# Residual update at the sublayer boundary: chunks 4 to 7 of the new residual are formed in PSUM, consumed there by ScalarE and VectorE, and copied back to `h` by ScalarE; the VectorE order around it is retuned

A Trainium2 kernel in raw Bass, reviewed for correctness before it was run.

## The reference

~~~python
import numpy as np
import jax
import jax.numpy as jnp
from jax import lax
D_MODEL = 1024
BATCH = 1
SEQ = 512
DEPTH = 4
N_MIXERS = 3
HEAD_DIM = 64
N_HEADS = D_MODEL // HEAD_DIM
Q_BLOCK = 128
NSA_KV_GROUPS = 4
NSA_CMP_LEN = 32
NSA_CMP_STRIDE = 16
NSA_CMP_HIDDEN = 256
NSA_SEL_LEN = 64
NSA_TOP_N = 16
NSA_WINDOW = 512
NSA_IN_DIM = N_HEADS * HEAD_DIM + 6 * NSA_KV_GROUPS * HEAD_DIM + 3 * N_HEADS
SB_IN_DIM = 3 * N_HEADS * HEAD_DIM
SWA_KV_HEADS = 2
SWA_WINDOW = 128
SWA_IN_DIM = (N_HEADS + 2 * SWA_KV_HEADS) * HEAD_DIM
D_FF = 2816
CONV_WIDTH = 3
RMS_EPS = 1e-6
NEG_INF = -1e30
SEL_FORCE = 1e4
N_NSA_LAYERS = (DEPTH + 2) // 3
N_SB_LAYERS = (DEPTH + 1) // 3
N_SWA_LAYERS = DEPTH // 3
kernel_name = "hybrid_nsa_stickbreak_swasink_convffn"
def rms_norm(x, g):
    x32 = x.astype(jnp.float32)
    y = x32 * lax.rsqrt(jnp.mean(x32 * x32, axis=-1, keepdims=True) + RMS_EPS)
    return (y * g.astype(jnp.float32)).astype(x.dtype)
def alibi_slopes(n_heads):
    return jnp.asarray(2.0 ** (-8.0 * np.arange(1, n_heads + 1) / n_heads), dtype=jnp.float32)
def masked_softmax(s, mask, axis):
    s = jnp.where(mask, s, NEG_INF)
    m = jnp.max(s, axis=axis, keepdims=True)
    e = jnp.where(mask, jnp.exp(s - m), 0.0)
    return e / jnp.maximum(jnp.sum(e, axis=axis, keepdims=True), 1e-30)
def nsa_mixer(h, w_in, cmp_pos, cmp_w1, cmp_w2, w_out):
    B, S, _ = h.shape
    H, G, dh = N_HEADS, NSA_KV_GROUPS, HEAD_DIM
    R = H // G
    W = NSA_WINDOW
    n_q = S // Q_BLOCK
    f32 = jnp.float32
    scale = dh ** -0.5
    hd, kd = H * dh, G * dh
    cuts = [hd + c * kd for c in range(7)]
    q, k_cmp, v_cmp, k_sel, v_sel, k_win, v_win, g_logit = jnp.split(h @ w_in, cuts, axis=-1)
    n_cmp = (S - NSA_CMP_LEN) // NSA_CMP_STRIDE + 1
    cmp_start = np.arange(n_cmp) * NSA_CMP_STRIDE
    cmp_idx = cmp_start[:, None] + np.arange(NSA_CMP_LEN)[None, :]
    def compress(u, c):
        blocks = u.reshape(B, S, G, dh)[:, cmp_idx] + cmp_pos[c][None, None, :, None, :]
        flat = blocks.transpose(0, 1, 3, 2, 4).reshape(B, n_cmp, G, NSA_CMP_LEN * dh)
        return jax.nn.silu(flat @ cmp_w1[c]) @ cmp_w2[c]
    ck = compress(k_cmp, 0)
    cv = compress(v_cmp, 1)
    cmp_end = jnp.asarray(cmp_idx[:, -1], dtype=jnp.int32)
    n_sel = S // NSA_SEL_LEN
    sel_start = np.arange(n_sel) * NSA_SEL_LEN
    overlap = (cmp_start[:, None] < sel_start[None, :] + NSA_SEL_LEN) & (cmp_start[:, None] + NSA_CMP_LEN > sel_start[None, :])
    sel_map = jnp.asarray(overlap.astype(np.float32))
    n_top = min(NSA_TOP_N, n_sel)
    ks_blk = k_sel.reshape(B, n_sel, NSA_SEL_LEN, G, dh).transpose(0, 3, 1, 2, 4)
    vs_blk = v_sel.reshape(B, n_sel, NSA_SEL_LEN, G, dh).transpose(0, 3, 1, 2, 4)
    b_ix = jnp.arange(B)[:, None, None, None]
    g_ix = jnp.arange(G)[None, :, None, None]
    pad = ((0, 0), (W, 0), (0, 0), (0, 0))
    kw_pad = jnp.pad(k_win.reshape(B, S, G, dh), pad)
    vw_pad = jnp.pad(v_win.reshape(B, S, G, dh), pad)
    gates = jax.nn.sigmoid(g_logit.astype(f32)).astype(h.dtype)
    gates = gates.reshape(B, n_q, Q_BLOCK, G, R, 3).transpose(1, 0, 2, 3, 4, 5)
    qb_all = q.reshape(B, n_q, Q_BLOCK, G, R, dh).transpose(1, 0, 2, 3, 4, 5)
    slopes = alibi_slopes(H).reshape(G, R)
    def block(args):
        qb, gb, i = args
        t = i * Q_BLOCK + jnp.arange(Q_BLOCK)
        dist_c = (t[:, None] - cmp_end[None, :]).astype(f32)
        s_c = jnp.einsum('btgrd,bngd->bgrtn', qb, ck).astype(f32) * scale - slopes[:, :, None, None] * dist_c
        p_cmp = masked_softmax(s_c, dist_c >= 0, -1)
        o_cmp = jnp.einsum('bgrtn,bngd->btgrd', p_cmp.astype(cv.dtype), cv)
        imp = jnp.einsum('bgrtn,nj->bgtj', p_cmp, sel_map)
        blk = jnp.arange(n_sel)[None, :]
        cur = (t // NSA_SEL_LEN)[:, None]
        forced = (blk == 0) | (blk == cur) | (blk == cur - 1)
        causal_blk = blk * NSA_SEL_LEN <= t[:, None]
        imp = jnp.where(forced, SEL_FORCE, jnp.where(causal_blk, imp, NEG_INF))
        _, sel_idx = lax.top_k(imp, n_top)
        kg = ks_blk[b_ix, g_ix, sel_idx]
        vg = vs_blk[b_ix, g_ix, sel_idx]
        key_pos = sel_idx[..., None] * NSA_SEL_LEN + jnp.arange(NSA_SEL_LEN)
        dist_s = (t[None, None, :, None, None] - key_pos).astype(f32)
        s_s = jnp.einsum('btgrd,bgtnld->bgrtnl', qb, kg).astype(f32) * scale
        s_s = s_s - slopes[None, :, :, None, None, None] * dist_s[:, :, None]
        p_s = masked_softmax(s_s, (dist_s >= 0)[:, :, None], (-2, -1))
        o_sel = jnp.einsum('bgrtnl,bgtnld->btgrd', p_s.astype(vg.dtype), vg)
        kw = lax.dynamic_slice_in_dim(kw_pad, i * Q_BLOCK, W + Q_BLOCK, axis=1)
        vw = lax.dynamic_slice_in_dim(vw_pad, i * Q_BLOCK, W + Q_BLOCK, axis=1)
        s_pos = i * Q_BLOCK - W + jnp.arange(W + Q_BLOCK)
        dist_w = (t[:, None] - s_pos[None, :]).astype(f32)
        mask_w = (dist_w >= 0) & (dist_w < W) & (s_pos[None, :] >= 0)
        s_w = jnp.einsum('btgrd,blgd->bgrtl', qb, kw).astype(f32) * scale - slopes[:, :, None, None] * dist_w
        p_w = masked_softmax(s_w, mask_w, -1)
        o_win = jnp.einsum('bgrtl,blgd->btgrd', p_w.astype(vw.dtype), vw)
        return gb[..., 0:1] * o_cmp + gb[..., 1:2] * o_sel + gb[..., 2:3] * o_win
    out = lax.map(block, (qb_all, gates, jnp.arange(n_q)))
    out = out.transpose(1, 0, 2, 3, 4, 5).reshape(B, S, hd)
    return out @ w_out
def stick_breaking_mixer(h, w_in, w_out):
    B, S, _ = h.shape
    H, dh = N_HEADS, HEAD_DIM
    n_q = S // Q_BLOCK
    scale = dh ** -0.5
    q, k, v = jnp.split(h @ w_in, 3, axis=-1)
    qb_all = q.reshape(B, n_q, Q_BLOCK, H, dh).transpose(1, 0, 3, 2, 4)
    k = k.reshape(B, S, H, dh)
    v = v.reshape(B, S, H, dh)
    s_pos = jnp.arange(S)
    def block(args):
        qb, i = args
        t = i * Q_BLOCK + jnp.arange(Q_BLOCK)
        z = jnp.einsum('bhtd,bshd->bhts', qb, k).astype(jnp.float32) * scale
        mask = s_pos[None, :] < t[:, None]
        log_1m = jnp.where(mask, jax.nn.log_sigmoid(-z), 0.0)
        log_a = jax.nn.log_sigmoid(z) + lax.cumsum(log_1m, axis=3, reverse=True) - log_1m
        a = jnp.where(mask, jnp.exp(log_a), 0.0)
        return jnp.einsum('bhts,bshd->bthd', a.astype(v.dtype), v)
    out = lax.map(block, (qb_all, jnp.arange(n_q)))
    out = out.transpose(1, 0, 2, 3, 4).reshape(B, S, H * dh)
    return out @ w_out
def swa_sink_mixer(h, w_in, sinks, w_out):
    B, S, _ = h.shape
    H, G, dh = N_HEADS, SWA_KV_HEADS, HEAD_DIM
    R = H // G
    W = SWA_WINDOW
    n_q = S // Q_BLOCK
    f32 = jnp.float32
    scale = dh ** -0.5
    q, k, v = jnp.split(h @ w_in, [H * dh, H * dh + G * dh], axis=-1)
    qb_all = q.reshape(B, n_q, Q_BLOCK, G, R, dh).transpose(1, 0, 2, 3, 4, 5)
    pad = ((0, 0), (W, 0), (0, 0), (0, 0))
    k_pad = jnp.pad(k.reshape(B, S, G, dh), pad)
    v_pad = jnp.pad(v.reshape(B, S, G, dh), pad)
    slopes = alibi_slopes(H).reshape(G, R)
    sink = sinks.astype(f32).reshape(G, R)[None, :, :, None, None]
    def block(args):
        qb, i = args
        t = i * Q_BLOCK + jnp.arange(Q_BLOCK)
        kw = lax.dynamic_slice_in_dim(k_pad, i * Q_BLOCK, W + Q_BLOCK, axis=1)
        vw = lax.dynamic_slice_in_dim(v_pad, i * Q_BLOCK, W + Q_BLOCK, axis=1)
        s_pos = i * Q_BLOCK - W + jnp.arange(W + Q_BLOCK)
        dist = (t[:, None] - s_pos[None, :]).astype(f32)
        mask = (dist >= 0) & (dist < W) & (s_pos[None, :] >= 0)
        s = jnp.einsum('btgrd,blgd->bgrtl', qb, kw).astype(f32) * scale - slopes[:, :, None, None] * dist
        s = jnp.where(mask, s, NEG_INF)
        m = jnp.maximum(jnp.max(s, axis=-1, keepdims=True), sink)
        e = jnp.where(mask, jnp.exp(s - m), 0.0)
        p = e / (jnp.sum(e, axis=-1, keepdims=True) + jnp.exp(sink - m))
        return jnp.einsum('bgrtl,blgd->btgrd', p.astype(vw.dtype), vw)
    out = lax.map(block, (qb_all, jnp.arange(n_q)))
    out = out.transpose(1, 0, 2, 3, 4, 5).reshape(B, S, H * dh)
    return out @ w_out
def conv_ffn(h, w_up, conv_w, conv_b, w_down):
    u = h @ w_up
    C = u.shape[-1]
    u = lax.conv_general_dilated(
        u, conv_w[:, None, :].astype(u.dtype), window_strides=(1,),
        padding=[(CONV_WIDTH - 1, 0)], dimension_numbers=('NWC', 'WIO', 'NWC'),
        feature_group_count=C) + conv_b
    gate, val = jnp.split(u, 2, axis=-1)
    return (jax.nn.silu(gate) * val) @ w_down
def setup_inputs(seed: int = 0) -> dict:
    key = jax.random.key(seed)
    ks = jax.random.split(key, 20)
    f32 = jnp.float32
    hd = N_HEADS * HEAD_DIM
    def nrm(k, shape, fan_in):
        return jax.random.normal(k, shape, f32) * fan_in ** -0.5
    return {
        'x': jax.random.normal(ks[0], (BATCH, SEQ, D_MODEL), f32),
        'norm_g': 1.0 + 0.1 * jax.random.normal(ks[1], (DEPTH, 4, D_MODEL), f32),
        'nsa_w_in': nrm(ks[2], (N_NSA_LAYERS, D_MODEL, NSA_IN_DIM), D_MODEL),
        'nsa_cmp_pos': 0.1 * jax.random.normal(ks[3], (N_NSA_LAYERS, 2, NSA_CMP_LEN, HEAD_DIM), f32),
        'nsa_cmp_w1': nrm(ks[4], (N_NSA_LAYERS, 2, NSA_CMP_LEN * HEAD_DIM, NSA_CMP_HIDDEN), NSA_CMP_LEN * HEAD_DIM),
        'nsa_cmp_w2': nrm(ks[5], (N_NSA_LAYERS, 2, NSA_CMP_HIDDEN, HEAD_DIM), NSA_CMP_HIDDEN),
        'nsa_w_out': nrm(ks[6], (N_NSA_LAYERS, hd, D_MODEL), hd),
        'sb_w_in': nrm(ks[7], (N_SB_LAYERS, D_MODEL, SB_IN_DIM), D_MODEL),
        'sb_w_out': nrm(ks[8], (N_SB_LAYERS, hd, D_MODEL), hd),
        'swa_w_in': nrm(ks[9], (N_SWA_LAYERS, D_MODEL, SWA_IN_DIM), D_MODEL),
        'swa_sinks': 0.5 * jax.random.normal(ks[10], (N_SWA_LAYERS, N_HEADS), f32),
        'swa_w_out': nrm(ks[11], (N_SWA_LAYERS, hd, D_MODEL), hd),
        'ffn_w_up': nrm(ks[12], (DEPTH, D_MODEL, 2 * D_FF), D_MODEL),
        'ffn_conv_w': nrm(ks[13], (DEPTH, CONV_WIDTH, 2 * D_FF), CONV_WIDTH),
        'ffn_conv_b': 0.02 * jax.random.normal(ks[14], (DEPTH, 2 * D_FF), f32),
        'ffn_w_down': nrm(ks[15], (DEPTH, D_FF, D_MODEL), D_FF),
    }
def reference(x, norm_g, nsa_w_in, nsa_cmp_pos, nsa_cmp_w1, nsa_cmp_w2, nsa_w_out,
              sb_w_in, sb_w_out, swa_w_in, swa_sinks, swa_w_out,
              ffn_w_up, ffn_conv_w, ffn_conv_b, ffn_w_down):
    h = x
    for layer in range(DEPTH):
        kind, j = layer % N_MIXERS, layer // N_MIXERS
        u = rms_norm(h, norm_g[layer, 0])
        if kind == 0:
            u = nsa_mixer(u, nsa_w_in[j], nsa_cmp_pos[j], nsa_cmp_w1[j], nsa_cmp_w2[j], nsa_w_out[j])
        elif kind == 1:
            u = stick_breaking_mixer(u, sb_w_in[j], sb_w_out[j])
        else:
            u = swa_sink_mixer(u, swa_w_in[j], swa_sinks[j], swa_w_out[j])
        h = h + rms_norm(u, norm_g[layer, 1])
        u = conv_ffn(rms_norm(h, norm_g[layer, 2]), ffn_w_up[layer], ffn_conv_w[layer], ffn_conv_b[layer], ffn_w_down[layer])
        h = h + rms_norm(u, norm_g[layer, 3])
    return h
_drawn_inputs = setup_inputs
def setup_inputs(seed=0):
    import zlib
    import numpy as np
    out = dict(_drawn_inputs(seed))
    spreads = {}
    factors = {}
    for name, (base, spread) in spreads.items():
        noise = np.random.default_rng([zlib.crc32(name.encode()), seed]).standard_normal(out[name].shape)
        drawn = base * np.exp(spread * noise) if base else spread * noise
        out[name] = jnp.asarray(drawn.astype(out[name].dtype))
    for name, factor in factors.items():
        out[name] = (out[name] * factor).astype(out[name].dtype)
    return out
~~~

## The kernel before

This version passed the check below.

Parts that the change does not touch are left out, as marked.

~~~python
from contextlib import ExitStack
import numpy as np
import concourse.bass as bass
from concourse import mybir
F32 = mybir.dt.float32
F32R = mybir.dt.float32r
ALU = mybir.AluOpType
ACT = mybir.ActivationFunctionType
AX_X = mybir.AxisListType.X
P = 128
D = 1024
T = 512
DC = D // P
TC = T // P
TH = T // 2
DEPTH = 4
H = 16
DH = 64
G = 4
R = H // G
SG = 2
DFF = 2816
FC = DFF // P
CMP_LEN, CMP_STRIDE, CMP_HID = 32, 16, 256
N_CMP = (T - CMP_LEN) // CMP_STRIDE + 1
NB = 32
EPS = 1e-6
SCALE = DH ** -0.5
LN_EXP = "natural_log_exp_and_others"
OM_FREE = 2
RING = 4
AHEAD = 3
UP_PANELS = FC // 2
UP_UNITS = 4 * UP_PANELS
DOWN_UNITS = FC
OUT_UNITS = 2 * DC // 2
KIND = ["nsa", "sb", "swa", "nsa"]
MIX_PANELS = {"nsa": 8, "sb": 6, "swa": 3}
MIX_READS = {"nsa": [(1, 0), (1, 0), (0, 1), (1, 0), (1, 1), (0, 0), (1, 1), (0, 0)], "sb": [(1, 0)] * 4 + [(0, 1)] * 2,
             "swa": [(1, 0), (1, 1), (1, 0)]}
L1_UNITS = (8, 9, 11, 12, 14, 15, 17, 18)
QB_UNITS = (10, 13, 16, 19)
MIX_UNITS = {"nsa": 28, "sb": 24, "swa": 10}
# ... lines 44 to 58 left out
class Plan:
    def __init__(self, kinds):
# ... lines 61 to 64 left out
        for kind in kinds:
# ... lines 66 to 76 left out
            self.up_p.append(p)
            self.down_p.append(p + UP_PANELS)
            p += UP_PANELS + 2
        self.units = u
def hybrid_layers(nc, ins, out, kinds=KIND):
    plan = Plan(kinds)
    base0 = (nc.sbuf_base + 63) // 64 * 64
    with ExitStack() as ctx:
        def sem(name):
            return ctx.enter_context(nc.semaphore(name))
        K = 1024
        A_ = 96 * K
        T_ = 184 * K
# ... lines 90 to 99 left out
        h = fixed("h", [P, DC, T], F32)
        xh = fixed("xh", [P, DC, T], F32R)
        xl = fixed("xl", [P, DC, T], F32R)
        w_raw = fixed("w_raw", [P, RING, 1024], F32)
        w_hi = fixed("w_hi", [P, RING, 1024], F32R)
        w_lo = fixed("w_lo", [P, RING, 1024], F32R)
        small = Space(T_, 208 * K - 128)
        ones = small("ones", [P, P], F32)
        norm_g = small("norm_g", [P, DEPTH * 4, DC], F32)
        conv_w = small("conv_w", [P, 3, 2 * FC], F32)
        conv_b = small("conv_b", [P, 2 * FC], F32)
        eps = small("eps", [P, 1], F32)
        gg = small("gg", [P, 2 * DEPTH - 1], F32)
# ... lines 113 to 119 left out
        norm_t = Space(t_start, small.end)
        sq = norm_t("sq", [P, 4, T], F32)
        ss = norm_t("ss", [P, T], F32)
        rn = norm_t("rn", [P, T], F32)
        dh = norm_t("dh", [P, 2, T], F32)
        arena = Space(A_, T_)
        ah = arena("ah", [P, FC, T], F32R)
        al = arena("al", [P, FC, T], F32R)
        mix_u = Space(A_, T_)("mix_u", [P, 4, T], F32)
        ffn_u = Space(24 * K, 32 * K)("ffn_u", [P, 4, T], F32)
        psum = ctx.enter_context(nc.psum_tensor("psum", [P, 8, 512], F32))
        consts_landed = sem("consts_landed")
        conv_landed = sem("conv_landed")
        x_landed = [sem(f"x_landed{k}") for k in range(DC // 2)]
        raw_landed = [sem(f"raw_landed{k}") for k in range(RING)]
        hi_done = sem("hi_done")
        split_done = sem("split_done")
        bank_done = sem("bank_done")
        qb_done = sem("qb_done")
        units_done = sem("units_done")
        evac_v = sem("evac_v")
        evac_s = sem("evac_s")
        ones_set = sem("ones_set")
        v_chain = sem("v_chain")
        s_chain = sem("s_chain")
        g_chain = sem("g_chain")
        sq_done = sem("sq_done")
        ss_done = sem("ss_done")
        ssum_done = sem("ssum_done")
        r_done = sem("r_done")
        sqa_done = sem("sqa_done")
        ssq_done = sem("ssq_done")
        hg_done = sem("hg_done")
        x0_done = sem("x0_done")
        xa_done = sem("xa_done")
        gg_done = sem("gg_done")
        u_done = sem("u_done")
        h_done = sem("h_done")
        xh_done = sem("xh_done")
        x_ready = sem("x_ready")
        sqh_done = sem("sqh_done")
        ssh_done = sem("ssh_done")
        rsum_done = sem("rsum_done")
        rsum_read = sem("rsum_read")
        rb_done = sem("rb_done")
        zeros_set = sem("zeros_set")
        xo_done = sem("xo_done")
        tap_done = sem("tap_done")
        conv_done = sem("conv_done")
        silu_done = sem("silu_done")
        prod_done = sem("prod_done")
        ah_done = sem("ah_done")
        a_ready = sem("a_ready")
        out_landed = sem("out_landed")
        v_after, s_after = [0], [0]
        for kind in kinds:
            for reads in (MIX_READS[kind] + [(1, 0)] * 2 if kind else []) + [(1, 0)] * UP_PANELS + [(1, 0)] * 2:
                v_after.append(v_after[-1] + reads[0])
                s_after.append(s_after[-1] + reads[1])
        def panel_free(pe, p, i=None, step=0):
            if p >= 2:
                pe.wait_ge(evac_v, at(i, step, v_after[p - 1]))
                if s_after[p - 1]:
                    pe.wait_ge(evac_s, s_after[p - 1])
        def bank(p, o):
            return psum[:, 4 * (p % 2) + o, :]
        def load_unit(sp, src, u, i=None):
            if u >= RING or i is not None:
                sp.wait_ge(split_done, at(i, 4, u - RING + 1))
            sp.dma_start(w_raw[:, u % RING, :], src).then_inc(raw_landed[u % RING], 16)
        def load_units(sp, w, first, u0, count, done=0):
            head = min(count, RING)
            for k in range(done, head):
                load_unit(sp, w[first + k], u0 + k)
            turns = (count - head) // RING
# ... lines 195 to 200 left out
        def split_hi(act, u, i=None):
            if u >= plan.units:
                return
            act.wait_ge(raw_landed[u % RING], at(i, 16, 16 * (u // RING + 1)))
            if u >= RING or i is not None:
                act.wait_ge(units_done, at(i, 4, u - RING + 1))
            nc.scalar.activation(w_hi[:, u % RING, :], w_raw[:, u % RING, :], ACT.Copy).then_inc(hi_done, 1)
        def split_lo(dve, u, i=None):
            if u >= plan.units:
# ... lines 210 to 245 left out
        def first_panel(pe, p, u0, n):
            panel_free(pe, p)
            for j in range(4):
# ... lines 249 to 251 left out
                for k in range(2):
                    c = 2 * j + k
                    parts = [(0, T)] if c or n == 0 else [(0, TH), (TH, T)]
                    for lo, hi in parts:
                        if hi < T:
                            pe.wait_ge(xa_done, n)
                        else:
                            pe.wait_ge(xh_done, 8 * n + c + 1)
                        pe.wait_ge(split_done, u + 1)
                        for o in range(4):
# ... lines 262 to 290 left out
        def x_panel(pe, p, u0, n, i=None, step=0, turn=4, ready=None, banks=None, before=None):
            panel_free(pe, p, i, step)
            for j in range(4):
                if before:
                    before(j)
                pe.wait_ge(ready or x_ready, 8 * n + 2 * j + 2)
                pe_u = u0 + j
                pe.wait_ge(split_done, at(i, turn, pe_u + 1))
                unit_matmuls(p, pe_u, lambda k: xh[:, 2 * j + k, :], lambda k: xl[:, 2 * j + k, :], j == 0, j == 3,
                             banks if j == 3 else None)
        def pe_rsum(pe, n, p, by_token):
# ... lines 302 to 309 left out
        def act_rb(act, ch, n, p, by_token):
            act.wait_ge(rsum_done, n + 1)
            if by_token:
                act.wait_ge(s_chain, ch.then(nc.scalar.activation(rt[:], bank(p, 2)[:, 0:TC], ACT.Ln, bias=eps[:])))
                nc.scalar.activation(rt[:], rt[:], ACT.Exp, scale=-0.5)
            a = nc.scalar.activation(rb[:], bank(p, 3), ACT.Ln, bias=eps[:])
            a.then_inc(rsum_read, 1)
            act.wait_ge(rsum_read, n + 1)
            nc.scalar.activation(rb[:], rb[:], ACT.Exp, scale=-0.5).then_inc(rb_done, 1)
        def pe_post(pe, s, p):
            panel_free(pe, p + 1)
            for a in range(2):
# ... lines 322 to 326 left out
                else:
                    pe.wait_ge(sq_done, 8 * (s + 1))
                nc.tensor.matmul(mean_half(p, a), ones[:], sq[:, 3, half], start=False, stop=True).then_inc(ssum_done, 1)
        def mean_half(p, a):
            return bank(p + 1, 2 + a)[:, 0:TH]
        def act_squares(act, s, half, p, u_end):
            if half:
                act.wait_ge(ss_done, s + 1)
                if s < 2 * len(kinds) - 1:
                    nc.scalar.activation(dh[:, 1, :], h[:, 0, :], ACT.Copy, scale=norm_g[:, 2 * s + 2, 0:1]).then_inc(hg_done, 1)
            for o in range(4):
                if o < 3:
                    act.wait_ge(bank_done, 6 * s + 3 * half + o + 1)
                else:
                    act.wait_ge(units_done, u_end)
                if half and o == 3:
                    nc.scalar.activation(sq[:, 3, 0:TH], bank(p, 3)[:, 0:TH], ACT.Square).then_inc(sqa_done, 1)
                    nc.scalar.activation(sq[:, 3, TH:T], bank(p, 3)[:, TH:T], ACT.Square).then_inc(sq_done, 1)
                else:
                    nc.scalar.activation(sq[:, o, :], bank(p, o), ACT.Square).then_inc(sq_done, 1)
        def dve_take_u(dve, s, p, u):
            for o in range(4):
                dve.wait_ge(sq_done, 8 * s + o + 1)
                nc.vector.tensor_copy(u[:, o, :], bank(p, o)).then_inc(u_done, 1)
            dve.wait_ge(u_done, 4 * (s + 1))
            dve.sem_inc(evac_v, 1)
        def dve_sum_squares(dve, s):
            dve.wait_ge(ss_done, s + 1)
            for o in range(3):
                dve.wait_ge(sq_done, 8 * s + 5 + o)
                dve.wait_ge(ssq_done, 3 * s + o)
                nc.vector.tensor_tensor(ss[:], ss[:], sq[:, o, :], ALU.add).then_inc(ssq_done, 1)
        def pool_sum_squares(pool, ch, s):
            pool.wait_ge(sq_done, 8 * s + 2)
            m = ch.then(nc.gpsimd.tensor_tensor(ss[:], sq[:, 0, :], sq[:, 1, :], ALU.add))
            pool.wait_ge(sq_done, 8 * s + 3)
            pool.wait_ge(g_chain, m)
            m = ch.then(nc.gpsimd.tensor_tensor(ss[:], ss[:], sq[:, 2, :], ALU.add))
            pool.wait_ge(sq_done, 8 * s + 4)
            pool.wait_ge(g_chain, m)
            nc.gpsimd.tensor_tensor(ss[:], ss[:], sq[:, 3, :], ALU.add).then_inc(ss_done, 1)
        def act_rn(act, ch, s, p):
            for a in range(2):
                half = slice(TH * a, TH * a + TH)
                act.wait_ge(ssum_done, 2 * s + a + 1)
                act.wait_ge(s_chain, ch.then(nc.scalar.activation(rn[:, half], mean_half(p, a), ACT.Ln, bias=eps[:])))
                nc.scalar.activation(rn[:, half], rn[:, half], ACT.Exp, scale=-0.5).then_inc(r_done, 1)
        def dve_update(dve, ch, s, u, p, u_split, g_post, g_pre):
            def low(c):
                dve.wait_ge(xh_done, 8 * (s + 1) + c + 1)
                nc.vector.scalar_tensor_tensor(xl[:, c, :], h[:, c, :], norm_g[:, g_pre, c:c + 1],
                                               xh[:, c, :].bitcast(F32), ALU.mult, ALU.subtract).then_inc(x_ready, 1)
            if u is None:
                for c in range(DC):
                    dve.wait_ge(x_landed[c // 2], 16)
                    low(c)
                    if c % 2:
                        split_lo(dve, c // 2)
                return
            def update(c):
                if c < 4:
                    src, d = u[:, c, :], dh[:, c % 2, :]
                else:
                    src = d = bank(p, c - 4)
                dve.wait_ge(v_chain, ch.then(nc.vector.scalar_tensor_tensor(d, src, norm_g[:, g_post, c:c + 1], rn[:], ALU.mult, ALU.mult)))
                nc.vector.tensor_tensor(h[:, c, :], h[:, c, :], d, ALU.add).then_inc(h_done, 1)
            if g_pre is None:
                dve.wait_ge(r_done, 2 * s + 2)
                for c in range(DC):
                    if c >= 2:
                        dve.wait_ge(h_done, 8 * s + c - 1)
                    update(c)
                dve.wait_ge(h_done, 8 * s + DC)
                dve.sem_inc(evac_v, 1)
                return
            for a in range(2):
                half = slice(TH * a, TH * a + TH)
                dve.wait_ge(r_done, 2 * s + a + 1)
                m = ch.then(nc.vector.scalar_tensor_tensor(dh[:, 0, half], u[:, 0, half], gg[:, s:s + 1], rn[:, half], ALU.mult, ALU.mult))
                dve.wait_ge(hg_done, s + 1)
                dve.wait_ge(v_chain, m)
                nc.vector.tensor_tensor(dh[:, 0, half], dh[:, 0, half], dh[:, 1, half], ALU.add).then_inc(x0_done, 1)
            dve.wait_ge(x0_done, 2 * (s + 1))
            update(1)
            dve.wait_ge(xh_done, 8 * (s + 1) + 1)
            nc.vector.tensor_tensor(xl[:, 0, :], dh[:, 0, :], xh[:, 0, :].bitcast(F32), ALU.subtract).then_inc(x_ready, 1)
            dve.wait_ge(x_ready, 8 * (s + 1) + 1)
            update(2)
            low(1)
            dve.wait_ge(h_done, 8 * s + 2)
            update(3)
            low(2)
            split_lo(dve, u_split)
            update(0)
            for c in range(4, DC):
                dve.wait_ge(h_done, 8 * s + c)
                update(c)
                low(c - 1)
            low(DC - 1)
            dve.sem_inc(evac_v, 1)
        def act_update(act, s, g_pre, u_split=None):
            def high(c):
                nc.scalar.activation(xh[:, c, :], h[:, c, :], ACT.Copy, scale=norm_g[:, g_pre, c:c + 1]).then_inc(xh_done, 1)
            def square(k, c):
                if k >= 4:
                    act.wait_ge(ssh_done, 8 * (s + 1) + k - 3)
                nc.scalar.activation(sq[:, k % 4, :], h[:, c, :], ACT.Square).then_inc(sqh_done, 1)
            if s < 0:
                for c in range(DC):
                    act.wait_ge(x_landed[c // 2], 16)
                    high(c)
                    square(c, c)
                    if c % 2:
                        split_hi(act, c // 2)
                return
            for a in range(2):
                half = slice(TH * a, TH * a + TH)
                act.wait_ge(x0_done, 2 * s + a + 1)
                x = nc.scalar.activation(xh[:, 0, half], dh[:, 0, half], ACT.Copy)
                if a == 0:
                    x.then_inc(xa_done, 1)
                else:
                    x.then_inc(xh_done, 1)
            for k, c in enumerate((1, 2, 3, 0, 4, 5, 6, 7)):
                act.wait_ge(h_done, 8 * s + k + 1)
                if c:
                    high(c)
                square(k, c)
                if k == 0:
                    split_hi(act, u_split)
        def pool_h_squares(pool, s):
            pool.wait_ge(sqh_done, 8 * (s + 1) + 4)
            nc.gpsimd.tensor_tensor(ss[:], sq[:, 0, :], sq[:, 1, :], ALU.add).then_inc(ssh_done, 2)
            for c in range(2, DC):
                pool.wait_ge(sqh_done, 8 * (s + 1) + c + 1)
                pool.wait_ge(ssh_done, 8 * (s + 1) + c)
                nc.gpsimd.tensor_tensor(ss[:], ss[:], sq[:, c % 4, :], ALU.add).then_inc(ssh_done, 1)
        def pe_ffn(pe, l, n):
            u0, p0 = plan.up_u[l], plan.up_p[l]
            first_panel(pe, p0, u0, n)
            pe_rsum(pe, n, p0 + 1, False)
            after_rsum(pe, p0 + 1, u0 + 4, n, False)
            x_panel(pe, p0 + 2, u0 + 8, n)
            with pe.Fori(0, (UP_PANELS - 3) // 2) as i:
                for k in range(2):
                    x_panel(pe, p0 + 3 + k, u0 + 12 + 4 * k, n, i, 2, 8)
            for half in range(2):
                d0, p = plan.down_u[l] + FC // 2 * half, plan.down_p[l] + half
                s = 2 * l + 1 if kinds[0] else l
                panel_free(pe, p)
                turns = (FC // 2 - 2) // 4
                def down_unit(k, i=None):
                    pe.wait_ge(a_ready, at(i, 8, FC * l + 2 * k + 2))
                    off = (lambda q: 2 * k + q) if i is None else (lambda q: 8 * i + (2 * k + q))
                    unit_products(pe, p, d0 + k, lambda q: ah[:, off(q), :], lambda q: al[:, off(q), :],
                                  k == 0, k == FC // 2 - 1, i)
                down_unit(0)
                with pe.Fori(0, turns) as i:
                    for k in range(1, 5):
                        down_unit(k, i)
                for k in range(1 + 4 * turns, FC // 2):
                    down_unit(k)
            pe_post(pe, s, p)
        def act_ffn_panel(act, l, p, i, steps):
            n4 = at(i, 8, 4 * (UP_PANELS * l + p))
            n2 = at(i, 4, 2 * (UP_PANELS * l + p))
            col = at(i, 4, 2 * p)
            if 0 in steps:
                if i is None or p == 0:
                    act.wait_ge(conv_landed, 32 * (l + 1))
                for q in (0, 1, 2, 3):
                    o = (0, 2, 1, 3)[q]
                    cc = col + (q // 2) + FC * (q % 2)
                    act.wait_ge(xo_done, n4 + (q + 1))
                    nc.scalar.activation(cv[:, o, :], xo[:, o, 2:T + 2], ACT.Identity, bias=conv_b[:, bass.ds(cc, 1)],
                                         scale=conv_w[:, 2, bass.ds(cc, 1)]).then_inc(tap_done, 1)
            if 1 in steps:
                for a in range(2):
                    act.wait_ge(conv_done, n4 + (2 * a + 1))
                    nc.scalar.activation(cv[:, a, :], cv[:, a, :], ACT.Silu).then_inc(silu_done, 1)
            if 2 in steps:
                for a in range(2):
                    act.wait_ge(prod_done, n2 + (a + 1))
                    nc.scalar.activation(ah[:, bass.ds(col + a, 1), :], cv[:, 2 + a, :], ACT.Copy).then_inc(ah_done, 1)
        def dve_ffn_panel(dve, ch, l, p, i, steps):
            n4 = at(i, 8, 4 * (UP_PANELS * l + p))
# ... lines 513 to 515 left out
            if 0 in steps:
                dve.wait_ge(units_done, at(i, 8, plan.up_u[l] + 4 * (p + 1)))
                if l or p:
                    dve.wait_ge(conv_done, n4)
                for q in range(4):
# ... lines 521 to 526 left out
            for a in range(2):
                if 1 + a in steps:
                    marks = []
                    for o in (a, 2 + a):
                        cc = col + (a + FC * (o // 2))
                        dve.wait_ge(tap_done, n4 + (2 * a + o // 2 + 1))
                        marks.append(ch.then(nc.vector.scalar_tensor_tensor(
                            cv[:, o, :], xo[:, o, 1:T + 1], conv_w[:, 1, bass.ds(cc, 1)], cv[:, o, :], ALU.mult, ALU.add)))
                    for o, m in zip((a, 2 + a), marks):
                        cc = col + (a + FC * (o // 2))
                        dve.wait_ge(v_chain, m)
                        nc.vector.scalar_tensor_tensor(
                            cv[:, o, :], xo[:, o, 0:T], conv_w[:, 0, bass.ds(cc, 1)], cv[:, o, :], ALU.mult, ALU.add).then_inc(conv_done, 1)
            if 3 in steps:
                for a in range(2):
# ... lines 542 to 569 left out
        def split_hi8(act, u, i):
            act.wait_ge(raw_landed[u % RING], i * 32 + 16 * (u // RING + 1))
            act.wait_ge(units_done, i * 8 + (u - RING + 1))
            nc.scalar.activation(w_hi[:, u % RING, :], w_raw[:, u % RING, :], ACT.Copy).then_inc(hi_done, 1)
        def split_lo8(dve, u, i):
            dve.wait_ge(hi_done, i * 8 + (u + 1))
# ... lines 576 to 639 left out
        NX = G * N_CMP
# ... lines 641 to 737 left out
        JOBS = {"nsa": 0, "swa": H, "sb": 0, None: 0}
# ... lines 739 to 741 left out
        SB_TILES = 5 * H // 2
# ... lines 743 to 796 left out
        def act_k(act, l, b, c0, n_o, rep=1):
            for o in range(n_o):
                act.wait_ge(kt_done, kc_before[l] + c0 + o + 1)
                for a in range(2):
                    g = 2 * o + a
                    src = ktmp[64 * a:64 * a + 64, o, :].unsqueeze(1).to_broadcast([64, rep, T])
                    for e in (a, 1 - a):
                        nc.scalar.activation(kh[b][64 * e:64 * e + 64, g * rep:(g + 1) * rep, :], src, ACT.Copy).then_inc(kh_done, 1)
        def dve_k_low(dve, ch, l, b, c0, n_o, rep=1):
            for o in range(n_o):
# ... lines 807 to 820 left out
                x.then_inc(k_ready, 1)
        def dve_q(dve, ch, l, half, p, u_end, scale, dst, banks=None):
            if banks is None:
                dve.wait_ge(units_done, u_end)
# ... lines 825 to 997 left out
        def act_attention(act, l, kind, late=None):
# ... lines 999 to 1001 left out
            def queries(it, r):
# ... lines 1003 to 1006 left out
                if it:
                    act.wait_ge(s_done, it * n + (s0 - n + 4 * R * (nb - 1) + 4 * (r + 1)))
                nc.scalar.activation(qs[s_, r, :], qt[s_, 2 * it + r // 2, :], ACT.Copy, scale=1.0 / slope(R * it + r)).then_inc(qh_done, 1)
            def turn(it, more):
                def exps(s):
# ... lines 1012 to 1021 left out
                def copy(s):
                    nk = tl[s][4]
                    act.wait_ge(t_done, it * n + (s0 + s + 1))
                    act.wait_ge(pv_done, it * n + (s0 + s))
                    nc.scalar.activation(pt[:, s % 2, 0:nk * P], psum[:, half_of(l, 4 + s % 2), 0:nk * P], ACT.Copy).then_inc(pts_done, 1)
                for s in range(n):
                    exps(s)
# ... lines 1029 to 1041 left out
        STEPS = 4 * H
# ... lines 1043 to 1117 left out
        def act_query(act, l, it, r):
# ... lines 1119 to 1121 left out
            else:
                act.wait_ge(q_done, qn_before[l] + 2)
            nc.scalar.activation(qs[s_, r, :], qt[s_, 2 * it + r // 2, :], ACT.Copy, scale=1.0 / slope(R * it + r)).then_inc(qh_done, 1)
        def dve_query(dve, l, it, r):
            a = r % 2
# ... lines 1127 to 1130 left out
        def act_steps(act, l, window_values):
            k = nsa_before[l]
            B = STEPS * k
            def exps(t):
                n = (step_of(t)[3] + 1) * P
                for a in range(2):
                    c = 2 * (t % 4) + a
                    v = raw_scores(t, a)[:, 0:n]
                    act.wait_ge(nb_done, 2 * (B + t) + a + 1)
                    nc.scalar.activation(v, v, ACT.Exp, scale=-1.0, bias=mins[:, c:c + 1], accum_out=rsums[:, c:c + 1]).then_inc(ne_done, 1)
            def copy(t):
                i = step_of(t)[3]
                n = (i + 1) * P if i >= 2 else 2 * (i + 1) * P
                act.wait_ge(nt_done, 2 * (B + t) + (1 if i >= 2 else 2))
                if t >= 2:
                    act.wait_ge(nv_done, B + t - 1)
                nc.scalar.activation(pt[:, 2 * (t % 2), 0:n], psum[:, half_of(l, 4), 0:n], ACT.Copy).then_inc(nca_done, 1)
            def window_twin(g):
                a = g % 2
                act.wait_ge(kt_done, kc_before[l] + 2 + g // 2 + 1)
                nc.scalar.activation(kh[1][64 * (1 - a):64 * (1 - a) + 64, g, :], kts[1][64 * a:64 * a + 64, g // 2, :], ACT.Copy).then_inc(wkx_done, 1)
            def output(c):
                act.wait_ge(nv_done, B + 16 * (c // 2) + 12 + 4 * (c % 2))
                nc.scalar.activation(xh[:, c, :], psum[:, half_of(l, 6 + c % 2), :], ACT.Copy).then_inc(oh_done, 1)
            exps(0)
            exps(1)
# ... lines 1157 to 1173 left out
        def dve_steps(dve, ch, l, window_keys):
            k = nsa_before[l]
            B = STEPS * k
# ... lines 1177 to 1194 left out
            def window_low(x):
# ... lines 1196 to 1200 left out
                else:
                    dve.wait_ge(v_chain, mark[0])
                    nc.vector.tensor_copy(kl[1][d_, g, :], kl[1][s_, g, :].bitcast(F32)).then_inc(wkl_done, 1)
            def low(c):
                dve.wait_ge(oh_done, 8 * l + c + 1)
                nc.vector.tensor_tensor(xl[:, c, :], psum[:, half_of(l, 6 + c % 2), :], xh[:, c, :].bitcast(F32), ALU.subtract).then_inc(o_ready, 1)
            def floor(t):
                c = 2 * (t % 4)
# ... lines 1209 to 1245 left out
        def pool_steps(pool, l):
            k = nsa_before[l]
            B = STEPS * k
# ... lines 1249 to 1275 left out
        def act_turn_o(act, l):
            for c in range(DC):
                act.wait_ge(ott_done, DC * turned_before[l] + c + 1)
                nc.scalar.activation(xh[:, c, :], turn_bank(l, c), ACT.Copy).then_inc(oh_done, 1)
                if c in (1, 5):
                    split_hi(act, plan.out_u[l] + c // 4 + AHEAD)
        def dve_turn_o(dve, l, c):
            dve.wait_ge(oh_done, 8 * l + c + 1)
            nc.vector.tensor_tensor(xl[:, c, :], turn_bank(l, c), xh[:, c, :].bitcast(F32), ALU.subtract).then_inc(o_ready, 1)
        def pe_out(pe, l):
            p, u = plan.out_p[l], plan.out_u[l]
# ... lines 1287 to 1325 left out
        def pe_nsa(pe, l):
            k, n, u0, p0 = nsa_before[l], 2 * l, plan.mix_u[l], plan.mix_p[l]
            A, B, S, C, W = p0 + 2, p0 + 3, p0 + 4, p0 + 5, p0 + 6
# ... lines 1329 to 1428 left out
        def act_nsa(act, ch, l):
# ... lines 1430 to 1432 left out
            act.wait_ge(mix_landed, 16 * small_before[l])
            nc.scalar.activation(gwh[:], gw[:], ACT.Copy).then_inc(gw_hi, 1)
            split_his(act, u0 + 4, 2)
            for c in range(2):
                act.wait_ge(xcf_done, 2 * k + c + 1)
                nc.scalar.activation(xch[c][:], xcf[c][:], ACT.Copy).then_inc(xch_done, 1)
            split_his(act, u0 + 6, 5)
            act.wait_ge(gate_turned, k + 1)
# ... lines 1441 to 1453 left out
            def exps(half):
                act.wait_ge(ca_done, 2 * k + half + 1)
                v = sp_[:, 2 * half:2 * half + 2, :]
                nc.scalar.activation(v, v, ACT.Exp, scale=-1.0).then_inc(ce_done, 1)
            for r in range(R):
                act_query(act, l, 0, r)
# ... lines 1460 to 1467 left out
        def dve_nsa(dve, ch, l):
# ... lines 1469 to 1551 left out
            def weighted(half):
                v = rows(half)
                dve.wait_ge(ce_done, 2 * k + half + 1)
                dve.wait_ge(v_chain, ch.then(nc.vector.tensor_reduce(stat(0, half), v, AX_X, ALU.add)))
                dve.wait_ge(v_chain, ch.then(nc.vector.tensor_scalar(stat(0, half), stat(0, half), 1e-30, None, ALU.max)))
                dve.wait_ge(v_chain, ch.then(nc.vector.reciprocal(stat(1, half), stat(0, half))))
# ... lines 1558 to 1759 left out
        def act_sb(act, ch, l):
# ... lines 1761 to 1787 left out
            def sigmoids(s):
# ... lines 1789 to 1793 left out
                act.wait_ge(share_done, n0 + s + 1)
                nc.scalar.activation(z, z, ACT.Sigmoid, scale=-1.0).then_inc(keep_done, 1)
            def copy(s):
                act.wait_ge(wt_turned, n0 + s + 1)
                if s >= 4:
                    act.wait_ge(spv_done, n0 + s - 3)
                nc.scalar.activation(wt[:, s % 4, :], psum[:, half_of(l, 4 + s % 2), :], ACT.Copy).then_inc(wt_done, 1)
            def output(c):
                act.wait_ge(spv_done, n0 + 10 * (c // 2 + 1))
                nc.scalar.activation(xh[:, c, :], psum[:, half_of(l, 6 + c % 2), :], ACT.Copy).then_inc(oh_done, 1)
            for s in range(4):
                sigmoids(s)
# ... lines 1806 to 1820 left out
        def dve_sb(dve, ch, l):
# ... lines 1822 to 1845 left out
            def copy(s):
# ... lines 1847 to 1849 left out
                nc.vector.tensor_copy(wt[:, s % 4, :], psum[:, half_of(l, 4 + s % 2), :]).then_inc(wx_done, 1)
            def low(c):
                dve.wait_ge(oh_done, 8 * l + c + 1)
                nc.vector.tensor_tensor(xl[:, c, :], psum[:, half_of(l, 6 + c % 2), :], xh[:, c, :].bitcast(F32), ALU.subtract).then_inc(o_ready, 1)
            for s in range(SB_TILES):
                if s >= 4 and s % 2 == 0:
# ... lines 1856 to 1859 left out
                if s >= 15 and s % 10 == 5:
                    low(s // 5 - 3)
                    low(s // 5 - 2)
            copy(SB_TILES - 3)
            copy(SB_TILES - 1)
            low(DC - 2)
            low(DC - 1)
            dve_out(dve, l)
        def pool_sb(pool, l):
# ... lines 1869 to 1891 left out
        block = ctx.enter_context(nc.Block())
        with_mix = kinds[0] is not None
        per = 2 if with_mix else 1
        @block.sync
        def _(sp):
            sp.dma_start(norm_g[:], ins["norm_g"]).then_inc(consts_landed, 16)
            sp.dma_start(ident[:], ins["ident"]).then_inc(consts_landed, 16)
            for k in range(DC // 2):
                sp.dma_start(h[:, 2 * k:2 * k + 2, :], ins["x"][:, 2 * k:2 * k + 2, :]).then_inc(x_landed[k], 16)
                if k < AHEAD:
                    load_unit(sp, ins[kinds[0] + "_in" if kinds[0] else "w_up"][k], k)
            for l, kind in enumerate(kinds):
                if l:
                    sp.wait_ge(conv_done, 4 * UP_PANELS * l)
                sp.dma_start(conv_w[:], ins["conv_w"][:, 3 * l:3 * l + 3, :]).then_inc(conv_landed, 16)
                sp.dma_start(conv_b[:], ins["conv_b"][:, l, :]).then_inc(conv_landed, 16)
                if kind:
                    sp_mixer(sp, l, kind)
                load_units(sp, ins["w_up"], UP_UNITS * l, plan.up_u[l], UP_UNITS, 0 if l or kind else AHEAD)
                load_units(sp, ins["w_down"], DOWN_UNITS * l, plan.down_u[l], DOWN_UNITS)
            last = per * len(kinds) - 1
            for c in range(DC):
                sp.wait_ge(h_done, 8 * last + c + 1)
                sp.dma_start(out[:, c, :], h[:, c, :]).then_inc(out_landed, 16)
            sp.wait_ge(out_landed, 16 * DC)
        @block.tensor
        def _(pe):
            pe.sem_inc(pv_done, 1)
            pe.wait_ge(ones_set, 1)
            for l, kind in enumerate(kinds):
                if kind:
                    pe_mixer(pe, l, kind)
                pe_ffn(pe, l, per * l + per - 1)
        @block.scalar
        def _(act):
            ch = Marks(s_chain)
            nc.scalar.preload_act_table_set(LN_EXP)
            act.wait_ge(ones_set, 1)
            act.wait_ge(consts_landed, 32)
            act_update(act, -1, 0)
            for l, kind in enumerate(kinds):
                last = l == len(kinds) - 1
                if kind:
                    act_mixer(act, ch, l, kind)
                    act_rn(act, ch, 2 * l, plan.out_p[l] + 1)
                    act_update(act, 2 * l, 4 * l + 2, plan.up_u[l] + AHEAD)
                s = per * l + per - 1
                act_ffn(act, ch, l, s, s)
                act_rn(act, ch, s, plan.down_p[l] + 1)
                if not last:
                    act_update(act, s, 4 * l + 4, plan.down_u[l] + FC + AHEAD)
        @block.vector
        def _(dve):
            ch = Marks(v_chain)
            dve.sem_inc(om_done, OM_FREE)
            nc.vector.memset(eps[:], EPS)
            nc.vector.memset(ones[:], 1.0 / D).then_inc(ones_set, 1)
            dve.wait_ge(consts_landed, 32)
            nc.vector.tensor_tensor(gg[:], norm_g[:, 1:15:2, 0:1].rearrange("p s o -> p (s o)"),
                                    norm_g[:, 2:16:2, 0:1].rearrange("p s o -> p (s o)"), ALU.mult).then_inc(gg_done, 1)
            dve.wait_ge(gg_done, 1)
            dve_update(dve, ch, -1, None, None, None, None, 0)
            for l, kind in enumerate(kinds):
                last = l == len(kinds) - 1
                if kind:
                    dve_mixer(dve, ch, l, kind)
                    dve_update(dve, ch, 2 * l, mix_u, plan.out_p[l] + 1, plan.up_u[l] + AHEAD, 4 * l + 1, 4 * l + 2)
                s = per * l + per - 1
                dve_ffn(dve, ch, l, s, s)
                dve_update(dve, ch, s, ffn_u, plan.down_p[l] + 1, plan.down_u[l] + FC + AHEAD, 4 * l + 3, None if last else 4 * l + 4)
        @block.gpsimd
        def _(pool):
            ch = Marks(g_chain)
            pool.sem_inc(oa_done, OM_FREE)
            pool_h_squares(pool, -1)
            for l, kind in enumerate(kinds):
                last = l == len(kinds) - 1
                if kind:
                    pool_mixer(pool, ch, l, kind)
                    pool_sum_squares(pool, ch, 2 * l)
                    pool_h_squares(pool, 2 * l)
                s = per * l + per - 1
                pool_ffn(pool, l)
                pool_sum_squares(pool, ch, s)
                if not last:
                    pool_h_squares(pool, s)
def units(w):
    k, n = w.shape
    return w.reshape(k // 256, 2, P, n // 512, 512).transpose(3, 0, 2, 1, 4).reshape(-1, P, 1024)
def layout(x, norm_g, nsa_w_in, nsa_cmp_pos, nsa_cmp_w1, nsa_cmp_w2, nsa_w_out, sb_w_in, sb_w_out,
           swa_w_in, swa_sinks, swa_w_out, ffn_w_up, ffn_conv_w, ffn_conv_b, ffn_w_down):
    a = {}
    a["x"] = x[0].T.reshape(DC, P, T).transpose(1, 0, 2)
    a["norm_g"] = norm_g.reshape(DEPTH * 4, DC, P).transpose(2, 0, 1)
    a["conv_w"] = ffn_conv_w.reshape(DEPTH * 3, 2 * FC, P).transpose(2, 0, 1)
    a["conv_b"] = ffn_conv_b.reshape(DEPTH, 2 * FC, P).transpose(2, 0, 1)
    up = ffn_w_up.reshape(DEPTH, DC // 2, 2, P, 2, UP_PANELS, 256)
    a["w_up"] = up.transpose(0, 5, 1, 3, 2, 4, 6).reshape(-1, P, 1024)
# ... lines 1990 to 2030 left out
def kernel(**inputs):
# ... lines 2032 to 2037 left out
    ins = {k: nc.dram_tensor(k, v.shape, mybir.dt.from_np(v.dtype), kind="ExternalInput").ap() for k, v in arrays.items()}
    out = nc.dram_tensor("out", (P, DC, T), F32, kind="ExternalOutput").ap()
# ... lines 2040 to 2044 left out
~~~

## The change

The update between sublayers should run faster on the critical path to the next projection. For chunks 4 to 7 VectorE leaves the new residual in the PSUM bank that already holds the mixer or FFN output. ScalarE takes its high part and its square from that bank, VectorE takes the low part from it, and ScalarE then writes the value back to `h`, counted by the new semaphore `hs_done`. The per-chunk `h_done` waits go away, and `low(3)` moves ahead of `update(0)`.

~~~diff
--- before.py
+++ after.py
@@ -154,8 +154,9 @@
         xa_done = sem("xa_done")
         gg_done = sem("gg_done")
         u_done = sem("u_done")
         h_done = sem("h_done")
+        hs_done = sem("hs_done")
         xh_done = sem("xh_done")
         x_ready = sem("x_ready")
         sqh_done = sem("sqh_done")
         ssh_done = sem("ssh_done")
@@ -370,12 +371,14 @@
                 half = slice(TH * a, TH * a + TH)
                 act.wait_ge(ssum_done, 2 * s + a + 1)
                 act.wait_ge(s_chain, ch.then(nc.scalar.activation(rn[:, half], mean_half(p, a), ACT.Ln, bias=eps[:])))
                 nc.scalar.activation(rn[:, half], rn[:, half], ACT.Exp, scale=-0.5).then_inc(r_done, 1)
+        def fresh(p, c):
+            return h[:, c, :] if p is None or c < 4 else bank(p, c - 4)
         def dve_update(dve, ch, s, u, p, u_split, g_post, g_pre):
             def low(c):
                 dve.wait_ge(xh_done, 8 * (s + 1) + c + 1)
-                nc.vector.scalar_tensor_tensor(xl[:, c, :], h[:, c, :], norm_g[:, g_pre, c:c + 1],
+                nc.vector.scalar_tensor_tensor(xl[:, c, :], fresh(p, c), norm_g[:, g_pre, c:c + 1],
                                                xh[:, c, :].bitcast(F32), ALU.mult, ALU.subtract).then_inc(x_ready, 1)
             if u is None:
                 for c in range(DC):
                     dve.wait_ge(x_landed[c // 2], 16)
@@ -388,9 +391,10 @@
                     src, d = u[:, c, :], dh[:, c % 2, :]
                 else:
                     src = d = bank(p, c - 4)
                 dve.wait_ge(v_chain, ch.then(nc.vector.scalar_tensor_tensor(d, src, norm_g[:, g_post, c:c + 1], rn[:], ALU.mult, ALU.mult)))
-                nc.vector.tensor_tensor(h[:, c, :], h[:, c, :], d, ALU.add).then_inc(h_done, 1)
+                new = h[:, c, :] if g_pre is None else fresh(p, c)
+                nc.vector.tensor_tensor(new, h[:, c, :], d, ALU.add).then_inc(h_done, 1)
             if g_pre is None:
                 dve.wait_ge(r_done, 2 * s + 2)
                 for c in range(DC):
                     if c >= 2:
@@ -416,22 +420,24 @@
             dve.wait_ge(h_done, 8 * s + 2)
             update(3)
             low(2)
             split_lo(dve, u_split)
+            low(3)
             update(0)
-            for c in range(4, DC):
-                dve.wait_ge(h_done, 8 * s + c)
+            update(4)
+            for c in range(5, DC):
                 update(c)
                 low(c - 1)
             low(DC - 1)
+            dve.wait_ge(hs_done, 4 * (s + 1))
             dve.sem_inc(evac_v, 1)
-        def act_update(act, s, g_pre, u_split=None):
+        def act_update(act, s, g_pre, u_split=None, p=None):
             def high(c):
-                nc.scalar.activation(xh[:, c, :], h[:, c, :], ACT.Copy, scale=norm_g[:, g_pre, c:c + 1]).then_inc(xh_done, 1)
+                nc.scalar.activation(xh[:, c, :], fresh(p, c), ACT.Copy, scale=norm_g[:, g_pre, c:c + 1]).then_inc(xh_done, 1)
             def square(k, c):
                 if k >= 4:
                     act.wait_ge(ssh_done, 8 * (s + 1) + k - 3)
-                nc.scalar.activation(sq[:, k % 4, :], h[:, c, :], ACT.Square).then_inc(sqh_done, 1)
+                nc.scalar.activation(sq[:, k % 4, :], fresh(p, c), ACT.Square).then_inc(sqh_done, 1)
             if s < 0:
                 for c in range(DC):
                     act.wait_ge(x_landed[c // 2], 16)
                     high(c)
@@ -451,8 +457,10 @@
                 act.wait_ge(h_done, 8 * s + k + 1)
                 if c:
                     high(c)
                 square(k, c)
+                if c >= 4:
+                    nc.scalar.activation(h[:, c, :], fresh(p, c), ACT.Copy).then_inc(hs_done, 1)
                 if k == 0:
                     split_hi(act, u_split)
         def pool_h_squares(pool, s):
             pool.wait_ge(sqh_done, 8 * (s + 1) + 4)
@@ -1933,14 +1941,14 @@
                 last = l == len(kinds) - 1
                 if kind:
                     act_mixer(act, ch, l, kind)
                     act_rn(act, ch, 2 * l, plan.out_p[l] + 1)
-                    act_update(act, 2 * l, 4 * l + 2, plan.up_u[l] + AHEAD)
+                    act_update(act, 2 * l, 4 * l + 2, plan.up_u[l] + AHEAD, plan.out_p[l] + 1)
                 s = per * l + per - 1
                 act_ffn(act, ch, l, s, s)
                 act_rn(act, ch, s, plan.down_p[l] + 1)
                 if not last:
-                    act_update(act, s, 4 * l + 4, plan.down_u[l] + FC + AHEAD)
+                    act_update(act, s, 4 * l + 4, plan.down_u[l] + FC + AHEAD, plan.down_p[l] + 1)
         @block.vector
         def _(dve):
             ch = Marks(v_chain)
             dve.sem_inc(om_done, OM_FREE)
~~~

## The check

The check is the build for the chip, then a run in the instruction-level simulator with its race detector on. The run must end, and the outputs must be finite and agree with the reference within bounds. The ways it can end:

A. it passes
B. a data race: two accesses to the same memory (SBUF, PSUM or DRAM) that nothing orders, a PSUM bank conflict among them
C. a semaphore race: a wait that different increments can meet, or an increment or clear that is not ordered with a wait and can change what the wait sees
D. deadlock or hang: instructions wait on each other for ever, whether the build finds the cycle, the simulator stops, or the run times out
E. NaN or inf turns up in an output or on the way
F. wrong values: finite, but they differ from the reference by more than the check allows
G. a read of memory that was never written or still holds another tile's data, or an access out of bounds
H. the build refuses the kernel: no space, an operand or instruction that the hardware rules do not allow, or a check of the builder such as low-precision accumulation
I. the chip stops the program with an error

## The review, before the run

**1. Bank `bank(p, c - 4)`, ScalarE against VectorE (least trust).**
- For c = 4..7 VectorE writes the bank in `update(c)`, and `h_done` releases ScalarE. ScalarE then reads the bank three times: `high(c)`, `square(k, c)`, and the new `activation(h[:, c, :], fresh(p, c), ACT.Copy)`.
- VectorE reads the same bank in `low(c)`, whose only wait is `dve.wait_ge(xh_done, 8 * (s + 1) + c + 1)`. That orders it after `high(c)` alone. Nothing orders `low(c)` against the square or the copy. `hs_done` is waited on only once, after `low(DC - 1)`.
- Times for chunk 4, by the engine formulas, counted from the end of `update(4)`: a ScalarE read of 512 PSUM elements takes about (172+512)/1.2 = 570 ns. So `high(4)` ends near 570, the square near 1140 and the copy near 1700.
- Meanwhile VectorE runs the two passes of `update(5)`, about 650 ns each, and starts `low(4)` near 1300. That falls inside ScalarE's copy from the same bank, on all four quadrants. For c = 7 no update intervenes, so `low(7)` can start as soon as `high(7)` ends, beside the square.
- Both sides only read, so no value is at stake in a plain memory model. The Trainium skill's PSUM page says that two engines on one bank and quadrant collide even read against read, with an error and wrong data.
- The shown older code keeps the two engines apart: `dve_take_u` waits on `sq_done` before copying a bank, and `dve_turn_o` follows `oh_done`. Before this change the `low` reads were of `h` in SBUF, where such an overlap is harmless.

**2. Releasing the bank to TensorE.**
- `evac_v` is incremented after the `hs_done` wait, so all ScalarE reads are finished. The completion of `low(7)`, now a PSUM read, is not awaited by VectorE before `dve.sem_inc(evac_v, 1)`.
- The next writer of these banks is panel p+2, or `pe_rsum` on it. TensorE gets there after `first_panel` on p+1. That panel should need `x_ready` up to 8n+8 for its `xl` products, although those lines are left out. If so, `low(7)` is ordered through `x_ready`.
- `pe_rsum` is also left out and is assumed to start with `panel_free`, as `pe_post` does.

**3. `hs_done` counts.** Each `act_update` with s >= 0 adds 4, for s = 0..6. VectorE waits for 4(s+1) at the same s. The last sublayer has `g_pre is None`, so it has neither increments nor a wait.

**4. `h` chunks 4 to 7.**
- ScalarE overwrites `h[:, c]` after `h_done` 8s+c+1, so VectorE's read of the old value is finished.
- The next VectorE read, and the final write to `h`, come after the `hs_done` wait. The output DMA follows the final `h_done`, where `new` is `h`.

**5. Removed `h_done` waits.**
- `dh[:, 0]` and `dh[:, 1]` are still guarded by `dve.wait_ge(h_done, 8 * s + 2)` for `update(3)` and `update(0)`. Chunks 4 to 7 do not use `dh`.
- The read after write on the bank between `update(c)` and `low(c)` goes through ScalarE by `h_done` and `xh_done`. `v_chain` still orders the two passes inside `update`.
- `ffn_u` appears to share space with `xh[:, 4:8]`. `high(4)` waits for the fifth update, so chunks 0 to 3 of `u` have been read by then.

**6. Deadlock.** `low(3)` before `update(0)` needs `high(3)`, which needs only `h_done` 8s+3, already issued. The copies need squares, whose `ssh_done` waits depend on the GpSimd sum, and that waits on nothing new. No cycle found.

**7. Operands and numerics.**
- Each VectorE instruction has one PSUM input. All PSUM writes are fp32, and the in-place add is element for element.
- The initial call passes `p=None`, so `fresh` gives `h`. The fp32 copy leaves the value unchanged. All chunks are written before they are read.

The case rests on item 1: an unordered access by two engines to one PSUM bank, on every boundary with a next sublayer. The remaining doubt is whether the detector counts two reads as a bank conflict.

A 0.33, B 0.57, C 0.02, D 0.02, E 0.01, F 0.02, G 0.01, H 0.01, I 0.01

Forecast: B

## The result

The version failed with a data race.

~~~text
PsumBankConflict: PSUM bank conflict (core 0): DVE READ(psum) and the earlier Activation READ(psum) both use PSUM bank 4, partitions 0-31, and nothing orders them: the earlier instruction is Activation instruction #317 and engine DVE is only synchronized with Activation instructions through #315. Two engines may not access one 2048-byte PSUM bank within the same 32-partition quadrant at the same time, reads included and whether or not their bytes overlap (here partitions 0-127 on Activation and 0-127 on DVE): the bank is one single-ported RAM per partition and the hardware does not arbitrate. On trn2 the NEFF runs to completion and NRT reports TRAINIUM_NC_ERROR_TYPE_PSUM_COLLISION (NRT_EXEC_COMPLETED_WITH_ERR, code 1004), a colliding read can return corrupted data and a colliding Activation or DVE write is mostly dropped; measured for every pairing of a PE write, an Activation read or write and a DVE read or write in one block, clean across quadrants and across banks. Order the two with a semaphore wait, or put them on different banks. (neuron-cc's scheduler fences such pairs, in a pass concourse does not run; Tile serializes the accesses to each PSUM bank.)
Prior Instruction I-13868 : ACT Activation out=[dt.float32@h_49_set+2048:[[4096, 128], [1, 512]]] in=[dt.float32@psum_set+2048:[[4096, 128], [1, 512]], 0, 1, 0] func=ActivationFunctionType.Copy  update:S[hs_done]++1
Current Instruction I-18194 : DVE TensorScalarPtr wait:S[xh_done]>=13 out=[dt.float32r@xl_51_set+2048:[[4096, 128], [1, 512]]] in=[dt.float32@psum_set+2048:[[4096, 128], [1, 512]], dt.float32@norm_g_56_set+20:[[128, 128], [1, 1]], dt.float32@xh_50_set+2048:[[4096, 128], [1, 512]]] op0=AluOpType.mult reverse0=False op1=AluOpType.subtract reverse1=False apply_transpose=False is_tensor_scalar_addr=False is_scalar_tensor_tensor=True is_tensor_tensor_scan=False negate_second_output=False  update:S[x_ready]++1
~~~

## The repair

A later version passed the same check. Against the failing version:

~~~diff
--- before.py
+++ after.py
@@ -371,18 +371,20 @@
                 half = slice(TH * a, TH * a + TH)
                 act.wait_ge(ssum_done, 2 * s + a + 1)
                 act.wait_ge(s_chain, ch.then(nc.scalar.activation(rn[:, half], mean_half(p, a), ACT.Ln, bias=eps[:])))
                 nc.scalar.activation(rn[:, half], rn[:, half], ACT.Exp, scale=-0.5).then_inc(r_done, 1)
         def fresh(p, c):
             return h[:, c, :] if p is None or c < 4 else bank(p, c - 4)
         def dve_update(dve, ch, s, u, p, u_split, g_post, g_pre):
             def low(c):
                 dve.wait_ge(xh_done, 8 * (s + 1) + c + 1)
+                if p is not None and c >= 4:
+                    dve.wait_ge(hs_done, 4 * s + c - 3)
                 nc.vector.scalar_tensor_tensor(xl[:, c, :], fresh(p, c), norm_g[:, g_pre, c:c + 1],
                                                xh[:, c, :].bitcast(F32), ALU.mult, ALU.subtract).then_inc(x_ready, 1)
             if u is None:
                 for c in range(DC):
                     dve.wait_ge(x_landed[c // 2], 16)
                     low(c)
                     if c % 2:
                         split_lo(dve, c // 2)
                 return
@@ -422,27 +424,26 @@
             low(2)
             split_lo(dve, u_split)
             low(3)
             update(0)
             update(4)
             for c in range(5, DC):
                 update(c)
                 low(c - 1)
             low(DC - 1)
-            dve.wait_ge(hs_done, 4 * (s + 1))
             dve.sem_inc(evac_v, 1)
         def act_update(act, s, g_pre, u_split=None, p=None):
             def high(c):
                 nc.scalar.activation(xh[:, c, :], fresh(p, c), ACT.Copy, scale=norm_g[:, g_pre, c:c + 1]).then_inc(xh_done, 1)
             def square(k, c):
                 if k >= 4:
                     act.wait_ge(ssh_done, 8 * (s + 1) + k - 3)
-                nc.scalar.activation(sq[:, k % 4, :], fresh(p, c), ACT.Square).then_inc(sqh_done, 1)
+                nc.scalar.activation(sq[:, k % 4, :], h[:, c, :], ACT.Square).then_inc(sqh_done, 1)
             if s < 0:
                 for c in range(DC):
                     act.wait_ge(x_landed[c // 2], 16)
                     high(c)
                     square(c, c)
                     if c % 2:
                         split_hi(act, c // 2)
                 return
             for a in range(2):
@@ -451,21 +452,22 @@
                 x = nc.scalar.activation(xh[:, 0, half], dh[:, 0, half], ACT.Copy)
                 if a == 0:
                     x.then_inc(xa_done, 1)
                 else:
                     x.then_inc(xh_done, 1)
             for k, c in enumerate((1, 2, 3, 0, 4, 5, 6, 7)):
                 act.wait_ge(h_done, 8 * s + k + 1)
                 if c:
                     high(c)
-                square(k, c)
                 if c >= 4:
                     nc.scalar.activation(h[:, c, :], fresh(p, c), ACT.Copy).then_inc(hs_done, 1)
+                    act.wait_ge(hs_done, 4 * s + c - 3)
+                square(k, c)
                 if k == 0:
                     split_hi(act, u_split)
         def pool_h_squares(pool, s):
             pool.wait_ge(sqh_done, 8 * (s + 1) + 4)
             nc.gpsimd.tensor_tensor(ss[:], sq[:, 0, :], sq[:, 1, :], ALU.add).then_inc(ssh_done, 2)
             for c in range(2, DC):
                 pool.wait_ge(sqh_done, 8 * (s + 1) + c + 1)
                 pool.wait_ge(ssh_done, 8 * (s + 1) + c)
                 nc.gpsimd.tensor_tensor(ss[:], ss[:], sq[:, c % 4, :], ALU.add).then_inc(ssh_done, 1)
~~~

## Which parts matter

Each of these was run through the same check:

- only the part of the repair at lines 380 to 380 (from `nc.vector.scalar_tensor_tensor(xl[:, c, :], fresh(p, c), norm_g[:, g_p`) of the failing version: passed the check
- only the part of the repair at lines 431 to 431 (from `dve.wait_ge(hs_done, 4 * (s + 1))`) of the failing version: failed with a data race, as before
- only the part of the repair at lines 439 to 439 (from `nc.scalar.activation(sq[:, k % 4, :], fresh(p, c), ACT.Square).then_in`) of the failing version: failed with a data race ("RaceCondition: Single-core race (core 0) / WRITE(h_49) without proper synchronization with prior op READ(h_49) which is Activation instruction #316, but this WRITE is only synchronized with Activation instructions through #314. / Prior Instruction I-13867 : ACT Activation wait:S[ssh_done]>=9 out=[dt.float32@sq_66_set:[[2048, 128], [1, 512]]] in=[dt.float32@h_49_set+2048:[[4096, 128], [1, 512]], 0, 1, 0] func=ActivationFunctionType.Square  update:S[sqh_done]++1")
- only the part of the repair at lines 460 to 463 (from `square(k, c)`) of the failing version: failed with a data race, as before

## Why

**The fault.** After the change, `fresh(p, c)` is `bank(p, c - 4)` for c from 4 to 7 in every update with s at least 0 that has a next sublayer. ScalarE then reads that bank three times per chunk: in `high(c)`, in `square(k, c)`, and in the copy `nc.scalar.activation(h[:, c, :], fresh(p, c), ACT.Copy).then_inc(hs_done, 1)`. VectorE reads the same bank in `low(c)`. Its only wait there is `dve.wait_ge(xh_done, 8 * (s + 1) + c + 1)`, and `xh_done` is incremented by `high(c)`, the first of the three reads. The square and the copy have no order against `low(c)`.

**How the message comes about.** The VectorE instruction waits for `xh_done` at 13, which is 8·1 + 4 + 1, so s = 0 and c = 4. The `norm_g` offset 20 is 2·8 + 4, that is, row 2 (`4 * l + 2` at l = 0) and chunk 4. The PSUM offset 2048 is 4·512 floats, which is bank 4.

The three ScalarE instructions for chunk 4 follow one another in the code. VectorE is synchronised through #315, which fits `high(4)`. The square is then #316, and the copy, which increments `hs_done`, is #317. The checker names the copy. By the same code the square is unordered too.

The change does wait for the copies, with `dve.wait_ge(hs_done, 4 * (s + 1))`, but only after `low(DC - 1)`. That protects the bank's next user and `h`, not the four `low` reads before it. Before the change `low` read `h` in SBUF, so an overlap with ScalarE touched no PSUM bank.

**What removes it.** The wait added in `low`, `dve.wait_ge(hs_done, 4 * s + c - 3)` for c at least 4, passed the check alone. The copy for chunk c brings `hs_done` to 4s + c − 3: 4s + 1 for c = 4 and 4s + 4 for c = 7. In the failing version's order the copy is the last of ScalarE's three reads. ScalarE's queue is in order, so the wait covers the square as well. This is a cure: `low(c)` starts on the bank only after ScalarE's three reads of it have finished.

**What does not.**
- Removing the final `hs_done` wait alone failed as before. With the new wait it is redundant, because `low(7)` already waits for the same count, 4s + 4.
- Moving the copy ahead of the square, with the ScalarE wait on `hs_done`, failed as before when run alone. `low(c)` still followed `high(c)` only.
- Letting the square read `h` alone failed with another race, a write of `h` against the square's earlier read of it. The writing instruction is not printed. The copy right after the square fits, since it writes the same chunk. In that order the square would also read the residual from before the update. That is from the code; the run stopped at the race.

The last two belong together. Copy first, wait, then square from `h` makes the copy ScalarE's last read of the bank. `hs_done` then comes one ScalarE pass earlier, and the square may overlap `low(c)` without sharing a bank. They look like a gain in time, not a part of the cure. No timing of either form is shown.

**Not settled.** The run stopped at chunk 4 of the first update. That chunks 5 to 7 and the later updates had the same fault follows from the code and was not run to a message.

## On a chip

Yes, it would do harm if the two reads overlap in time: the Trainium skill's PSUM page reports that ScalarE and VectorE reads of one bank and quadrant raise `PSUM_COLLISION` and mostly return wrong data, which here would go into `xl` or `h`, or into `sq` where the overlap is with the square. The tool message says of trn2 that the run completes with a `PSUM_COLLISION` error and that a colliding read can return corrupted data. That they do overlap at this place rests on estimated durations, not on a measurement.

## The review in hindsight

The forecast was right, and so was the cause. The deciding step was to list all three ScalarE reads of the bank and then ask which of them the one wait in `low(c)` covers: "That orders it after `high(c)` alone." The estimate that `low(4)` "falls inside ScalarE's copy from the same bank" named the very pair in the message.

The flaw is one of confidence. It kept 0.33 for a pass on the doubt "whether the detector counts two reads as a bank conflict". The skill page it relied on already says that reads against reads collide on the chip, and outcome B names a PSUM bank conflict, though neither says what the detector counts. Its own examples, `dve_take_u` waiting on `sq_done` and `dve_turn_o` following `oh_done`, showed the shown code keeping the two engines' reads of a bank in order.

## What to carry to other kernels

When an operand moves from SBUF to PSUM, look again at every pair of readers on different engines, since two reads that were harmless in SBUF can collide in one PSUM bank and quadrant. For each such bank list every access of the first engine, and check that the second engine waits on the last of them, not on the one that makes its data. A wait after the last consumer protects what comes later, not the reads before it; each read must be covered by a wait that stands ahead of it. If the first engine can copy the value to SBUF early and do its remaining work from there, it must wait for that copy before it reads it.
